# A change to a kernel

A Trainium2 kernel in Tile. Each change is traced through the code before it is run; then its result is given, and at the end why.

## The inputs

From the reference program:

~~~python
D_MODEL = 1024
BATCH = 1
SEQ = 1024
DEPTH = 2
MIX_WIDTH = D_MODEL
A_WIDTH = MIX_WIDTH // 2
B_WIDTH = MIX_WIDTH - A_WIDTH
A_HEADS = 4
A_V_HEAD = A_WIDTH // A_HEADS
A_QK_HEAD = A_V_HEAD // 2
B_HEAD = 64
B_Q_HEADS = B_WIDTH // B_HEAD
B_KV_HEADS = 2
B_REP = B_Q_HEADS // B_KV_HEADS
GRID_W = 64
ROPE_THETA = 10000.0
NUM_BUCKETS = 32
MAX_DISTANCE = 128
Q_BLOCK = 128
EPS = 1e-6
SPLIT_SIZES = [A_WIDTH, A_WIDTH, A_WIDTH, A_WIDTH,
               B_WIDTH, B_KV_HEADS * B_HEAD, B_KV_HEADS * B_HEAD, B_WIDTH]
IN_COLS = sum(SPLIT_SIZES)
SPLIT_POINTS = [int(v) for v in np.cumsum(SPLIT_SIZES)[:-1]]
kernel_name = "hymba_diffattn_gqa_axialrope_encoder"
_drawn_inputs = setup_inputs
def setup_inputs(seed: int = 0) -> dict:
    key = jax.random.key(seed)
    ks = jax.random.split(key, 10)
    f32 = jnp.float32
    x = jax.random.normal(ks[0], (BATCH, SEQ, D_MODEL), f32)
    rel_bias = 0.5 * jax.random.normal(ks[1], (NUM_BUCKETS, A_HEADS), f32)
    pre_norm_g = 1.0 + 0.05 * jax.random.normal(ks[2], (DEPTH, D_MODEL), f32)
    w_in = jax.random.normal(ks[3], (DEPTH, D_MODEL, IN_COLS), f32) * D_MODEL ** -0.5
    diff_lambda = 0.1 * jax.random.normal(ks[4], (DEPTH, 4, A_QK_HEAD), f32)
    diff_subln_g = 1.0 + 0.05 * jax.random.normal(ks[5], (DEPTH, A_V_HEAD), f32)
    q_norm_g = 1.0 + 0.05 * jax.random.normal(ks[6], (DEPTH, B_HEAD), f32)
    k_norm_g = 1.0 + 0.05 * jax.random.normal(ks[7], (DEPTH, B_HEAD), f32)
    w_out = jax.random.normal(ks[8], (DEPTH, MIX_WIDTH, D_MODEL), f32) * MIX_WIDTH ** -0.5
    post_norm_g = 1.0 + 0.05 * jax.random.normal(ks[9], (DEPTH, D_MODEL), f32)
    return {"x": x, "rel_bias": rel_bias, "pre_norm_g": pre_norm_g, "w_in": w_in,
            "diff_lambda": diff_lambda, "diff_subln_g": diff_subln_g,
            "q_norm_g": q_norm_g, "k_norm_g": k_norm_g, "w_out": w_out,
            "post_norm_g": post_norm_g}
def setup_inputs(seed=0):
    import zlib
    import numpy as np
    out = dict(_drawn_inputs(seed))
    spreads = {}
    factors = {'q_norm_g': 8.0, 'k_norm_g': 8.0}
    for name, (base, spread) in spreads.items():
        noise = np.random.default_rng([zlib.crc32(name.encode()), seed]).standard_normal(out[name].shape)
        drawn = base * np.exp(spread * noise) if base else spread * noise
        out[name] = __import__('jax').numpy.asarray(drawn.astype(out[name].dtype))
    for name, factor in factors.items():
        out[name] = (out[name] * factor).astype(out[name].dtype)
    return out
~~~

## The kernel

This version passes the check below. Parts that the changes do not touch are left out, as marked.

~~~python
import math
from contextlib import ExitStack
import concourse.bass as bass
import concourse.tile as tile
from concourse import mybir
from concourse.masks import make_identity
from concourse._compat import with_exitstack
F32 = mybir.dt.float32
F32R = mybir.dt.float32r
AF = mybir.ActivationFunctionType
ALU = mybir.AluOpType
AX = mybir.AxisListType
PSUM = bass.MemoryType.PSUM
DRAM = bass.MemoryType.DRAM
P = 128
S = 1024
D = 1024
NT = 8
# ... lines 19 to 26 stand in the diff
C_AQ, C_AK, C_AV, C_AG, C_BQ, C_BK, C_BG = 0, 512, 1024, 1536, 2048, 2560, 2816
@with_exitstack
# ... lines 29 to 34 stand in the diff
    sb = pool("sb", bufs=1)
    sm = pool("sm", bufs=1)
    ps = pool("ps", bufs=1, space=PSUM)
    dr = pool("dr", bufs=1, space=DRAM)
    uid = [0]
    def nm(p):
        uid[0] += 1
        return f"{p}{uid[0]}"
    def h_tile(shape, dt=F32):
        return sb.tile(shape, dt, tag="h", name=nm("h"), bufs=10)
    def w_tile(shape, dt=F32R):
        return sb.tile(shape, dt, tag="w", name=nm("w"), bufs=8)
    def e_tile(shape=(P, 1024), dt=F32):
        return sb.tile(list(shape), dt, tag="e", name=nm("e"), bufs=6)
    def y_tile(shape=(P, D), dt=F32):
        return sb.tile(list(shape), dt, tag="y", name=nm("y"), bufs=8)
    def o_tile(shape=(P, 512)):
        return sb.tile(list(shape), F32, tag="o", name=nm("o"), bufs=2)
    def s_tile(n=1, tag="s", bufs=12):
        return sm.tile([P, n], F32, tag=f"{tag}{n}", name=nm("s"), bufs=bufs)
    def ps_s(shape=(P, 1024), dt=F32):
        return ps.tile(list(shape), dt, tag="S", name=nm("pS"), bufs=2)
    def ps_t(shape=(P, 512), dt=F32):
        return ps.tile(list(shape), dt, tag="T", name=nm("pT"), bufs=2)
    def ps_o():
        return ps.tile([P, 512], F32, tag="O", name=nm("pO"), bufs=2)
    def d_tile(shape, name):
        return dr.tile(shape, F32, tag=name, name=name)
    def f(t):
        return t.bitcast(F32)
    def bcast_row(row, n):
        return row.broadcast_to([P, n])
# ... lines 67 to 99 stand in the diff
        per = 2048 // n
        for k0 in range(0, NK, per):
            raw = h_tile([P, per, n])
            hi = w_tile([P, per, n])
            lo = w_tile([P, per, n])
            step = per // 2
            for q in range(2):
                r0 = (k0 + q * step) * P
# ... lines 108 to 122 stand in the diff
            a, b = k // 4, k % 4
            mm3(dst, h[0][a][:, b, c0:c0 + P], h[1][a][:, b, c0:c0 + P], w[0][k], w[1][k], k)
    def mm_col(dst, h, w, cb):
        cs = slice(cb * P, cb * P + P)
        for k in range(NK):
            a, b = k // 4, k % 4
            mm3(dst, w[0][k][:, cs], w[1][k][:, cs], h[0][a][:, b, :], h[1][a][:, b, :], k)
    rep_d = d_tile([4, P, 2048], "rep_d")
    def build_bias_rows():
        rbT = s_tile(4, "rbT", 1)
        nc.sync.dma_start(rbT[:32], rel_bias)
        line_d = d_tile([4, 2048], "line_d")
        for j in range(2):
            oh = e_tile()
            nc.sync.dma_start(oh[:32], onehot[:, j * 1024:j * 1024 + 1024])
# ... lines 138 to 146 stand in the diff
    def prep(l):
        lam_init = 0.8 - 0.6 * math.exp(-0.3 * l)
        gsub = cst.tile([P, P], F32, tag="gsub", name=f"gsub{l}")
        neglam = cst.tile([P, 1], F32, tag="neglam", name=f"neglam{l}")
        tabs = h_tile([P, 4, NT, 64])
        dl = o_tile((P, 4, 64))
        nc.sync.dma_start(dl, diff_lambda[l:l + 1].broadcast_to([P, 4, 64]))
# ... lines 154 to 166 stand in the diff
            g = cst.tile([P, 64], F32, tag="ng", name=nm("ng"))
            gs = cst.tile([P, 64], F32, tag="ngs", name=nm("ngs"))
# ... lines 169 to 178 stand in the diff
    def first_weights(l):
        return load_w(w_in[l], C_BK, 256), load_w(w_in[l], C_BQ)
    def layer(l, hT, w_kv, w_q, tabs, gsub, neglam):
        last = l == DEPTH - 1
        lam_init = 0.8 - 0.6 * math.exp(-0.3 * l)
        wl = w_in[l]
        aq_d = d_tile([4, 64, 4, 1024], f"aq_d{l}")
        ak_d = d_tile([4, 2, P, S], f"ak_d{l}")
        av_d = d_tile([4, P, 2, NT, P], f"av_d{l}")
        bq_d = d_tile([4, P, 4, 512], f"bq_d{l}")
        bk_d = d_tile([P, 2, 2, S], f"bk_d{l}")
        bv_d = d_tile([P, 2, NT, P], f"bv_d{l}")
        ys = [None] * NT
        def gate_post(t, gi, src):
# ... lines 193 to 219 stand in the diff
            kk = e_tile((P, 2, 64))
# ... lines 221 to 229 stand in the diff
            def later():
# ... lines 231 to 255 stand in the diff
                                      f(sq_).rearrange("p (h j) c -> p h j c", j=2)[:, :, j, :])
            return later
        def av_post(t, src):
            sv = e_tile((P, 2, 512), F32R)
            split(sv[:, 0, :], sv[:, 1, :], src)
            for hl in range(2):
                nc.sync.dma_start(av_d[:, :, hl, t, :].rearrange("h p c -> p h c"),
                                  f(sv)[:, hl, :].rearrange("p (h c) -> p h c", c=P))
        queue = []
        def tok_chunk(w, post, n=512, tiles=range(NT), delay=2):
            for j, t in enumerate(tiles):
                pt = ps_o() if j % 2 else ps_s((P, 512))
                mm_tok(pt[:, :n], hT, t, w)
                while len(queue) >= delay:
                    queue.pop(0)()
                more = post(t, pt[:, :n])
                if more:
                    queue.append(more)
        def col_chunk(w, scale, store):
            for cb in range(4):
                pt = ps_s()
                for th in range(2):
                    mm_col(pt[:, th * 512:th * 512 + 512], hT[th], w, cb)
                    if queue and (cb or th):
# ... lines 280 to 287 stand in the diff
            for i in range(2):
                for c in range(2):
                    nc.sync.dma_start(dst[:, :, 2 * i + c, :],
                                      parts[i][c * 64:c * 64 + 64].rearrange("d (t k) -> d t k", k=P))
        def store_k(h, parts):
            for i in range(2):
                nc.sync.dma_start(ak_d[h, i], parts[i])
        lo4, hi4 = range(4), range(4, 8)
        tok_chunk(w_kv, bkv_post, 256, lo4, KD)
        tok_chunk(w_q, bq_post, 512, lo4, QD)
        tok_chunk(w_kv, bkv_post, 256, hi4, KD)
# ... lines 299 to 349 stand in the diff
            q = h_tile([P, 1536], F32R)
            for half in range(2):
                nc.sync.dma_start(f(q)[half * 64:half * 64 + 64, :1024], aq_d[h, :, g, :])
            nc.sync.dma_start(f(q)[:, 1024:], bq_d[h, :, g, :])
            return q
        def load_ak(h):
            K = h_tile([P, 2, S], F32R)
            for i in range(2):
                nc.sync.dma_start(f(K)[i * 64:i * 64 + 64], ak_d[h, i].rearrange("(c p) t -> p c t", p=64))
            T5 = h_tile([P, 1920])
            rows_h = rep_d[h]
            nc.sync.dma_start(T5, bass.AP(tensor=rows_h.tensor, offset=rows_h.offset + 127,
                                          ap=[[2047, P], [1, 1920]]))
            return K, T5
        def load_av(h):
            V = h_tile([P, 2, NT, P], F32R)
            nc.sync.dma_start(f(V), av_d[h])
            return V
        def load_bk(kv):
# ... lines 369 to 508 stand in the diff
            g_pre = e_tile()
            nc.sync.dma_start(g_pre, bcast_row(pre_norm_g[l + 1:l + 2, :], D))
        def mm_out(dst, yT, w):
            for k in range(NK):
                mm3(dst, yT[0][:, k, :], yT[1][:, k, :], w[0][k], w[1][k], k)
        def y_transposed(t):
            if t == NT - 1:
                yT = [e_tile((P, NK, P), F32R) for _ in range(2)]
            else:
                both = h_tile([P, 2, NK, P], F32R)
                yT = [both[:, i] for i in range(2)]
            for kh in range(2):
# ... lines 521 to 527 stand in the diff
        yTs = [y_transposed(0)]
        yn = [None] * NT
        ss = [[None] * NT for _ in range(2)]
        def out_half(nh, t, pY):
            if nh == 0:
# ... lines 533 to 549 stand in the diff
                nc.sync.dma_start(x1_d[rows, :], yn[t])
                prenorm_a(yn[t], g_pre, yn[t], xt)
        w = load_w(w_out[l], 0)
        for t in range(NT):
            pY = ps_o()
            mm_out(pY, yTs[t], w)
            if t + 1 < NT:
                yTs.append(y_transposed(t + 1))
            out_half(0, t, pY)
        w = load_w(w_out[l], 512)
        nxt = None
        if not last:
            nxt = (*first_weights(l + 1), *prep(l + 1))
        hN = []
        for t in range(NT):
            pY = ps_o()
            mm_out(pY, yTs[t], w)
            out_half(1, t, pY)
            finish(t)
            if not last:
                if t in (3, 6):
                    hN.append(new_h(t // 4))
                for u in {3: range(4), 6: (4, 5, 6), 7: (7,)}.get(t, ()):
                    prenorm_b(u, yn[u], hN[-1])
        return hN, nxt
    hT = [new_h(0), new_h(1)]
    given = None
    for t in range(NT):
        xt = y_tile()
        nc.sync.dma_start(xt, x[0, t * P:(t + 1) * P, :])
        if t == 0:
            g0 = e_tile()
            nc.sync.dma_start(g0, bcast_row(pre_norm_g[0:1, :], D))
        if t == 1:
            first = first_weights(0)
        if t == 4:
            given = (*first, *prep(0))
            build_bias_rows()
        ht = e_tile()
        prenorm_a(xt, g0, ht, ht)
        prenorm_b(t, ht, hT[t // 4])
    for l in range(DEPTH):
        hT, given = layer(l, hT, *given)
def _constants():
    import numpy as np
    rel = np.arange(2047) - 1023
    n = np.abs(rel)
    large = 8 + (np.log(np.maximum(n, 1).astype(np.float32) / np.float32(8))
                 / np.float32(math.log(16)) * np.float32(8)).astype(np.int32)
    bucket = np.where(rel > 0, 16, 0) + np.where(n < 8, n, np.minimum(large, 15))
    onehot = np.zeros((32, 2048), np.float32)
    onehot[bucket, np.arange(2047)] = 1.0
    inv = np.float32(10000.0) ** (-np.arange(0, 32, 2, dtype=np.float32) / np.float32(32))
    tok = np.arange(S)
    ang = np.concatenate([(tok // 64).astype(np.float32)[:, None] * inv,
                          (tok % 64).astype(np.float32)[:, None] * inv], axis=1)
    cos, sin = np.cos(ang), np.sin(ang)
    c2 = np.repeat(cos, 2, axis=1)
    s2 = np.stack([-sin, sin], axis=-1).reshape(S, 64)
    rope = np.stack([c2, s2]).reshape(2, NT, P, 64).transpose(2, 0, 1, 3)
    return onehot, np.ascontiguousarray(rope.astype(np.float32))
_INS = ['x', 'rel_bias', 'pre_norm_g', 'w_in', 'diff_lambda', 'diff_subln_g', 'q_norm_g', 'k_norm_g',
        'w_out', 'post_norm_g']
_OUTS = [((1, 1024, 1024), 'float32')]
def kernel(**inputs):
# ... lines 615 to 617 left out
    from concourse import mybir as _mybir
    from concourse.bass_utils import run_bass_kernel_spmd as _run
# ... lines 620 to 624 left out
    arrays, args = {}, []
    for name, a in named.items():
        arrays[f"in_{name}_dram"] = a
        args.append(nc.dram_tensor(f"in_{name}_dram", a.shape, _mybir.dt.from_np(a.dtype), kind="ExternalInput").ap())
    for i, (shape, dtype) in enumerate(_OUTS):
        dt = _mybir.dt.from_np(_np.dtype(dtype))
        args.append(nc.dram_tensor(f"out_{i}_dram", shape, dt, kind="ExternalOutput").ap())
    with _tile.TileContext(nc) as tc:
        hybrid_encoder(tc, *args)
    r = _run(nc, [arrays], core_ids=[0])
    got = tuple(r.results[0][f"out_{i}_dram"] for i in range(len(_OUTS)))
    return got[0]
~~~

## The check

Each version is built for the chip and then run in the instruction-level simulator with its race detector on. The run must end, and the outputs must be finite and agree with the reference within bounds. A version can fail by a data race, a semaphore race, a deadlock, NaN or inf, wrong values, a read of memory that it has not written, or a refusal by the build. The simulator fills memory that was never written with NaN and refuses most reads of bytes that still belong to an earlier tile. Tile gives a tile its slot at its first write; tiles of one tag take their slots in the order in which the code first writes them, while other ready work may be reordered; a deadlock over slots is found when the kernel is built.

## Change 1, to the kernel above

~~~diff
--- before.py
+++ after.py
@@ -19,8 +19,11 @@
 NK = 8
 DEPTH = 2
 EPS = 1e-6
-TD = 3
-PH = ()
+AD = 4
+BD = 2
+CD = 1
+PH = 1
+ORD = ('tensor', 'vector', 'scalar', 'gpsimd')
 YD = 2
 QD = 3
 KD = 3
@@ -29,6 +32,19 @@
 def hybrid_encoder(ctx, tc, x, rel_bias, pre_norm_g, w_in, diff_lambda, diff_subln_g,
                    q_norm_g, k_norm_g, w_out, post_norm_g, onehot, rope, out):
     nc = tc.nc
+    inorder = []
+    class Engine:
+        def __init__(self, eng):
+            self.eng = eng
+        def __getattr__(self, name):
+            fn = getattr(self.eng, name)
+            def call(*args, **kw):
+                ins = fn(*args, **kw)
+                if self.eng in inorder:
+                    tc.keep_in_program_order(ins)
+                return ins
+            return call
+    pe, dve, act, gps = Engine(nc.tensor), Engine(nc.vector), Engine(nc.scalar), Engine(nc.gpsimd)
     def pool(name, **kw):
         return ctx.enter_context(tc.tile_pool(name=name, **kw))
     cst = pool("cst", bufs=1)
@@ -67,33 +83,33 @@
     ident_w = e_tile((P, P))
     make_identity(nc, ident_w)
     identr = cst.tile([P, P], F32R, tag="identr", name="identr")
-    nc.vector.tensor_copy(identr, ident_w)
+    dve.tensor_copy(identr, ident_w)
     ident = f(identr)
     mhalf = cst.tile([P, 16], F32, tag="mhalf", name="mhalf")
-    nc.gpsimd.memset(mhalf, -0.5)
+    gps.memset(mhalf, -0.5)
     x1_d = d_tile([S, D], "x1_d")
     def rpow(dst, src, scale, eps):
         n = src.shape[-1]
-        nc.vector.tensor_scalar(dst, src, scale, eps, ALU.mult, ALU.add)
-        nc.gpsimd.tensor_tensor(dst, dst, mhalf[:, :n], ALU.pow)
+        dve.tensor_scalar(dst, src, scale, eps, ALU.mult, ALU.add)
+        gps.tensor_tensor(dst, dst, mhalf[:, :n], ALU.pow)
     def split(hi, lo, src):
-        nc.scalar.copy(hi, src)
-        nc.vector.tensor_tensor(lo, src, f(hi), ALU.subtract)
+        act.copy(hi, src)
+        dve.tensor_tensor(lo, src, f(hi), ALU.subtract)
     def new_h(th):
         return [[h_tile([P, 4, 512], F32R) for _ in range(2)] for _ in range(2)]
     def prenorm_a(xt, g, ht, junk):
         ss = s_tile()
-        nc.scalar.activation(junk, xt, AF.Square, accum_out=ss)
+        act.activation(junk, xt, AF.Square, accum_out=ss)
         rs = s_tile()
         rpow(rs, ss, 1.0 / D, EPS)
-        nc.vector.scalar_tensor_tensor(ht, xt, rs, g, ALU.mult, ALU.mult)
+        dve.scalar_tensor_tensor(ht, xt, rs, g, ALU.mult, ALU.mult)
     def prenorm_b(t, ht, hT):
         c0 = (t % 4) * P
         for kh in range(2):
             pT = ps_t((P, 4, P))
             for i in range(4):
                 k = kh * 4 + i
-                nc.tensor.transpose(pT[:, i, :], ht[:, k * P:(k + 1) * P], ident)
+                pe.transpose(pT[:, i, :], ht[:, k * P:(k + 1) * P], ident)
             split(hT[0][kh][:, :, c0:c0 + P], hT[1][kh][:, :, c0:c0 + P], pT)
     def load_w(src, c0, n=512):
         his, los = [], []
@@ -108,15 +124,15 @@
                 sl = slice(q * step, q * step + step)
                 nc.sync.dma_start(raw[:, sl, :],
                                   src[r0:r0 + step * P, c0:c0 + n].rearrange("(k p) c -> p k c", p=P))
-                nc.scalar.copy(hi[:, sl, :], raw[:, sl, :])
-                nc.gpsimd.tensor_tensor(lo[:, sl, :], raw[:, sl, :], f(hi[:, sl, :]), ALU.subtract)
+                act.copy(hi[:, sl, :], raw[:, sl, :])
+                gps.tensor_tensor(lo[:, sl, :], raw[:, sl, :], f(hi[:, sl, :]), ALU.subtract)
             his += [hi[:, i, :] for i in range(per)]
             los += [lo[:, i, :] for i in range(per)]
         return his, los
     def mm3(dst, xh, xl, wh, wl, k):
-        nc.tensor.matmul(dst, xh, wh, start=(k == 0), stop=False)
-        nc.tensor.matmul(dst, xh, wl, start=False, stop=False)
-        nc.tensor.matmul(dst, xl, wh, start=False, stop=(k == NK - 1))
+        pe.matmul(dst, xh, wh, start=(k == 0), stop=False)
+        pe.matmul(dst, xh, wl, start=False, stop=False)
+        pe.matmul(dst, xl, wh, start=False, stop=(k == NK - 1))
     def mm_tok(dst, hT, t, w):
         h, c0 = hT[t // 4], (t % 4) * P
         for k in range(NK):
@@ -138,9 +154,9 @@
             pl = ps_s()
             for i in range(2):
                 c = i * 512
-                nc.tensor.matmul(pl[:4, c:c + 512], rbT[:32], oh[:32, c:c + 512], start=True, stop=True)
+                pe.matmul(pl[:4, c:c + 512], rbT[:32], oh[:32, c:c + 512], start=True, stop=True)
             lt = e_tile()
-            nc.vector.tensor_scalar(lt[:4], pl[:4], -1.0, None, ALU.mult)
+            dve.tensor_scalar(lt[:4], pl[:4], -1.0, None, ALU.mult)
             nc.sync.dma_start(line_d[:, j * 1024:j * 1024 + 1024], lt[:4])
         for h in range(4):
             nc.sync.dma_start(rep_d[h], line_d[h:h + 1, :].broadcast_to([P, 2048]))
@@ -154,13 +170,13 @@
         lp = s_tile(2, "lp", 1)
         junk = o_tile((P, 64))
         for j in range(2):
-            nc.vector.tensor_tensor(junk, dl[:, 2 * j, :], dl[:, 2 * j + 1, :], ALU.mult)
-            nc.vector.tensor_reduce(out=lp[:, j:j + 1], in_=junk, axis=AX.X, op=ALU.add)
-        nc.scalar.activation(lp, lp, AF.Exp)
-        nc.vector.tensor_tensor(neglam, lp[:, 1:2], lp[:, 0:1], ALU.subtract)
-        nc.vector.tensor_scalar(neglam, neglam, 1.0, -lam_init, ALU.mult, ALU.add)
+            dve.tensor_tensor(junk, dl[:, 2 * j, :], dl[:, 2 * j + 1, :], ALU.mult)
+            dve.tensor_reduce(out=lp[:, j:j + 1], in_=junk, axis=AX.X, op=ALU.add)
+        act.activation(lp, lp, AF.Exp)
+        dve.tensor_tensor(neglam, lp[:, 1:2], lp[:, 0:1], ALU.subtract)
+        dve.tensor_scalar(neglam, neglam, 1.0, -lam_init, ALU.mult, ALU.add)
         nc.sync.dma_start(gsub, bcast_row(diff_subln_g[l:l + 1, :], P))
-        nc.vector.tensor_scalar(gsub, gsub, 1.0 - lam_init, None, ALU.mult)
+        dve.tensor_scalar(gsub, gsub, 1.0 - lam_init, None, ALU.mult)
         cs_t = e_tile((P, 2, NT, 64))
         nc.sync.dma_start(cs_t, rope)
         for j, gsrc in enumerate((q_norm_g, k_norm_g)):
@@ -169,10 +185,10 @@
             nc.sync.dma_start(g, bcast_row(gsrc[l:l + 1, :], 64))
             g2 = g.rearrange("p (i two) -> p i two", two=2)
             gs2 = gs.rearrange("p (i two) -> p i two", two=2)
-            nc.vector.tensor_copy(gs2[:, :, 0:1], g2[:, :, 1:2])
-            nc.vector.tensor_copy(gs2[:, :, 1:2], g2[:, :, 0:1])
+            dve.tensor_copy(gs2[:, :, 0:1], g2[:, :, 1:2])
+            dve.tensor_copy(gs2[:, :, 1:2], g2[:, :, 0:1])
             for i, gg in ((0, g), (1, gs)):
-                nc.vector.tensor_tensor(tabs[:, 2 * j + i], cs_t[:, i],
+                dve.tensor_tensor(tabs[:, 2 * j + i], cs_t[:, i],
                                         gg.rearrange("p (o c) -> p o c", o=1).broadcast_to([P, NT, 64]),
                                         ALU.mult)
         return tabs, gsub, neglam
@@ -193,27 +209,27 @@
             if ys[t] is None:
                 ys[t] = y_tile()
             dst = ys[t][:, gi * 512:gi * 512 + 512]
-            nc.scalar.activation(dst, src, AF.Silu)
+            act.activation(dst, src, AF.Silu)
             if gi == 0:
                 d4 = dst.rearrange("p (h c) -> p h c", c=P)
                 g4 = gsub.rearrange("p (o c) -> p o c", o=1).broadcast_to([P, 4, P])
-                nc.vector.tensor_tensor(d4, d4, g4, ALU.mult)
+                dve.tensor_tensor(d4, d4, g4, ALU.mult)
         def rope_norm(src, t, nh, tab, eps, scale, dst):
             sq = e_tile((P, nh, 64))
-            nc.scalar.activation(sq, src, AF.Square)
+            act.activation(sq, src, AF.Square)
             ms = s_tile(nh, "ms", 3)
-            nc.vector.tensor_reduce(out=ms, in_=sq, axis=AX.X, op=ALU.add)
+            dve.tensor_reduce(out=ms, in_=sq, axis=AX.X, op=ALU.add)
             ta = tabs[:, tab, t:t + 1, :].broadcast_to([P, nh, 64])
             tb = tabs[:, tab + 1, t:t + 1, :].broadcast_to([P, nh, 64])
-            nc.vector.tensor_tensor(dst, src, ta, ALU.mult)
+            dve.tensor_tensor(dst, src, ta, ALU.mult)
             s4 = src.rearrange("p h (i two) -> p h i two", two=2)
             q4 = sq.rearrange("p h (i two) -> p h i two", two=2)
             b4 = tb.rearrange("p h (i two) -> p h i two", two=2)
             for a in range(2):
-                nc.vector.tensor_tensor(q4[:, :, :, a], s4[:, :, :, 1 - a], b4[:, :, :, a], ALU.mult)
-            nc.vector.tensor_tensor(dst, dst, sq, ALU.add)
+                dve.tensor_tensor(q4[:, :, :, a], s4[:, :, :, 1 - a], b4[:, :, :, a], ALU.mult)
+            dve.tensor_tensor(dst, dst, sq, ALU.add)
             rpow(ms, ms, scale, eps)
-            nc.vector.tensor_tensor(dst, dst, ms.rearrange("p (h o) -> p h o", o=1).broadcast_to([P, nh, 64]),
+            dve.tensor_tensor(dst, dst, ms.rearrange("p (h o) -> p h o", o=1).broadcast_to([P, nh, 64]),
                                     ALU.mult)
         def bkv_post(t, src):
             kv = src.rearrange("p (h c) -> p h c", c=64)
@@ -221,9 +237,9 @@
             rope_norm(kv[:, 0:2], t, 2, 2, EPS, 1.0 / 64, kk)
             st = y_tile((P, 2, 2, 2, 64), F32R)
             for dup in range(2):
-                nc.scalar.copy(st[:, :, 0, dup, :], kk)
+                act.copy(st[:, :, 0, dup, :], kk)
             for dup in range(2):
-                nc.vector.tensor_tensor(st[:, :, 1, dup, :], kk, f(st[:, :, 0, 0, :]), ALU.subtract)
+                dve.tensor_tensor(st[:, :, 1, dup, :], kk, f(st[:, :, 0, 0, :]), ALU.subtract)
             sv = e_tile((P, 2, 2, 64), F32R)
             split(sv[:, :, 0, :], sv[:, :, 1, :], kv[:, 2:4])
             nc.sync.dma_start(bv_d[:, :, t, :], f(sv).rearrange("p h a c -> p h (a c)"))
@@ -231,25 +247,25 @@
                 pk = ps_t((P, 4, P), F32R)
                 for hh in range(2):
                     for hl in range(2):
-                        nc.tensor.transpose(pk[:, hh * 2 + hl, :],
+                        pe.transpose(pk[:, hh * 2 + hl, :],
                                             st[:, hh, hl].rearrange("p a c -> p (a c)"), identr)
                 sk = y_tile((P, 4, P), F32R)
-                nc.scalar.copy(sk, f(pk))
+                act.copy(sk, f(pk))
                 nc.sync.dma_start(bk_d[:, :, :, t * P:(t + 1) * P].rearrange("p a b c -> p (a b) c"), f(sk))
             return later
         def bq_post(t, src):
             qq = e_tile((P, 8, 64))
             rope_norm(src.rearrange("p (h c) -> p h c", c=64), t, 8, 0, 64 * EPS, 1.0, qq)
             st = y_tile((P, 8, 2, 64), F32R)
-            nc.scalar.copy(st[:, :, 0, :], qq)
-            nc.gpsimd.tensor_tensor(st[:, :, 1, :], qq, f(st[:, :, 0, :]), ALU.subtract)
+            act.copy(st[:, :, 0, :], qq)
+            gps.tensor_tensor(st[:, :, 1, :], qq, f(st[:, :, 0, :]), ALU.subtract)
             def later():
                 sq_ = y_tile((P, 8, P), F32R)
                 for hh in range(2):
                     pq = ps_t((P, 4, P), F32R)
                     for i in range(4):
-                        nc.tensor.transpose(pq[:, i, :], st[:, hh * 4 + i].rearrange("p a c -> p (a c)"), identr)
-                    nc.scalar.copy(sq_[:, hh * 4:hh * 4 + 4, :], f(pq))
+                        pe.transpose(pq[:, i, :], st[:, hh * 4 + i].rearrange("p a c -> p (a c)"), identr)
+                    act.copy(sq_[:, hh * 4:hh * 4 + 4, :], f(pq))
                 c0 = (t % 2) * P
                 for j in range(2):
                     nc.sync.dma_start(bq_d[:, :, t // 2, j * 256 + c0:j * 256 + c0 + P].rearrange("h p c -> p h c"),
@@ -280,8 +296,8 @@
                         queue.pop(0)()
                 hi = e_tile(dt=F32R)
                 lo = e_tile(dt=F32R)
-                nc.scalar.activation(hi, pt, AF.Copy, scale=scale)
-                nc.vector.scalar_tensor_tensor(lo, pt, scale, f(hi), ALU.mult, ALU.subtract)
+                act.activation(hi, pt, AF.Copy, scale=scale)
+                dve.scalar_tensor_tensor(lo, pt, scale, f(hi), ALU.mult, ALU.subtract)
                 store(cb, (f(hi), f(lo)))
         def store_q(h, parts):
             dst = aq_d[h].rearrange("d g (t x k) -> d (g t) x k", t=2, x=4)
@@ -299,51 +315,192 @@
         tok_chunk(w_q, bq_post, 512, hi4, QD)
         col_chunk(load_w(wl, C_AQ), -0.125, store_q)
         col_chunk(load_w(wl, C_AK), 1.0, store_k)
+        inorder[:] = [nc.tensor]
         tok_chunk(load_w(wl, C_AV), av_post)
         tok_chunk(load_w(wl, C_AG), lambda t, s: gate_post(t, 0, s))
         tok_chunk(load_w(wl, C_BG), lambda t, s: gate_post(t, 1, s))
-        av_parts, trans, late = [], [], []
-        def tick():
-            for i, (n, fn) in enumerate(late):
-                late[i] = (n - 1, fn)
-            while late and late[0][0] <= 0:
-                late.pop(0)[1]()
-        def step(unit, out=None):
-            more = unit()
-            tick()
-            ready = bool(av_parts)
-            while len(trans) >= TD:
-                trans.pop(0)()
-            if ready:
-                av_parts.pop(0)()
-            def run():
-                more()
-                if out:
-                    av_parts.extend(out)
-            trans.append(run)
-        def flush():
-            while trans or av_parts or late:
-                tick()
-                if trans:
-                    trans.pop(0)()
-                if av_parts:
-                    av_parts.pop(0)()
-        def transpose_probs(e, aT, qi, pool_halves=()):
+        now = [0]
+        trans, parts, later_q = [], [], []
+        def after(delay, fn, mid=False):
+            later_q.append((now[0] + delay, mid, fn))
+        def run_later(mid):
+            due = [q for q in later_q if q[0] <= now[0] and q[1] == mid]
+            later_q[:] = [q for q in later_q if q not in due]
+            due = [q[2] for q in due]
+            for fn in due:
+                fn()
+        def transpose_unit(e, aT, qi, pool_half):
             c0 = qi * P
+            rest = []
             for kh in range(2):
                 pT = ps_t((P, 4, P))
                 for i in range(4):
                     k = kh * 4 + i
-                    nc.tensor.transpose(pT[:, i, :], e[:, k * P:(k + 1) * P], ident)
+                    pe.transpose(pT[:, i, :], e[:, k * P:(k + 1) * P], ident)
                 hi = aT[0][:, kh * 4:kh * 4 + 4, c0:c0 + P]
                 lo = aT[1][:, kh * 4:kh * 4 + 4, c0:c0 + P]
-                if kh in pool_halves:
+                if kh == pool_half:
                     full = e[:, kh * 512:kh * 512 + 512].rearrange("p (k c) -> p k c", c=P)
-                    nc.scalar.copy(full, pT)
-                    nc.vector.tensor_copy(hi, full)
-                    nc.gpsimd.tensor_tensor(lo, full, f(hi), ALU.subtract)
+                    act.copy(full, pT)
+                    def fin(hi=hi, lo=lo, full=full):
+                        dve.tensor_copy(hi, full)
+                        gps.tensor_tensor(lo, full, f(hi), ALU.subtract)
                 else:
-                    split(hi, lo, pT)
+                    act.copy(hi, pT)
+                    def fin(hi=hi, lo=lo, pT=pT):
+                        dve.tensor_tensor(lo, pT, f(hi), ALU.subtract)
+                rest.append(fin)
+            return rest
+        def tick(item, nxt):
+            rest = []
+            if trans and trans[0][0] <= now[0]:
+                rest = trans.pop(0)[1]()
+            if item:
+                item[0]()
+            run_later(True)
+            if nxt:
+                nxt()
+            if parts:
+                parts.pop(0)()
+            if item:
+                item[1]()
+            for fn in rest:
+                fn()
+            run_later(False)
+            now[0] += 1
+        def a_items(q, K, T5, t, qi, aT, r0, out):
+            bias = T5[:, 896 - P * t:896 - P * t + 1024]
+            es = [None, None]
+            sums = s_tile(2, "asum", 4)
+            items = []
+            for c in range(2):
+                def scores(c=c, box=[]):
+                    pS = ps_s()
+                    for i in range(2):
+                        x0 = qi * 512 + i * 256 + c * P
+                        for kh in range(2):
+                            n = slice(kh * 512, kh * 512 + 512)
+                            pe.matmul(pS[:, n], q[:, x0:x0 + P], K[:, c, n], start=(i == 0), stop=(i == 1))
+                    return pS
+                def reduce(pS, c=c):
+                    es[c] = e_tile()
+                    m = s_tile()
+                    dve.tensor_tensor_reduce(out=es[c], in0=pS, in1=bias, op0=ALU.add, op1=ALU.min,
+                                             scale=1.0, scalar=3.0e38, accum_out=m)
+                    return m
+                def expo(pS, m, c=c):
+                    act.activation(es[c], es[c], AF.Exp, bias=m, scale=-1.0, accum_out=sums[:, c:c + 1])
+                    if c == 1:
+                        after(CD, combine)
+                items.append((scores, reduce, expo))
+            def combine():
+                rec = s_tile(2, "arec", 4)
+                dve.reciprocal(rec, sums)
+                cc = s_tile()
+                dve.scalar_tensor_tensor(cc, sums[:, 0:1], neglam, rec[:, 1:2], ALU.mult, ALU.mult)
+                dve.tensor_copy(r0[:, qi:qi + 1], rec[:, 0:1])
+                a, b = es
+                gps.tensor_scalar(b, b, cc, 0.0, ALU.mult, ALU.add)
+                gps.tensor_tensor(a, a, b, ALU.add)
+                def go():
+                    return transpose_unit(a, aT, qi, None) + [lambda: parts.extend(out or [])]
+                trans.append((now[0] + AD, go))
+            return items
+        def a_out(h, g, V, aT, r0):
+            box = []
+            def part(i):
+                if i == 0:
+                    box.append(ps_o())
+                pO = box[0][:, 0:256]
+                for k in (2 * i, 2 * i + 1):
+                    pe.matmul(pO, V[:, 0, k, :], aT[0][:, k, :], start=(k == 0), stop=False)
+                    pe.matmul(pO, V[:, 0, k, :], aT[1][:, k, :], start=False, stop=False)
+                    pe.matmul(pO, V[:, 1, k, :], aT[0][:, k, :], start=False, stop=(k == NK - 1))
+                if i == 3:
+                    after(0, lambda: finish(box[0]))
+            def finish(pO):
+                oT = o_tile((P, 256))
+                act.copy(oT, pO[:, 0:256])
+                p4 = pO[:, 256:512].rearrange("p (q c) -> p q c", c=P)
+                ms = s_tile(2, "oms", 3)
+                yv = [ys[g * 2 + qi][:, h * P:(h + 1) * P] for qi in range(2)]
+                def norm():
+                    for qi in range(2):
+                        pe.transpose(p4[:, qi, :], oT[:, qi * P:(qi + 1) * P], ident)
+                    for qi in range(2):
+                        act.activation(oT[:, :P], p4[:, qi, :], AF.Square, accum_out=ms[:, qi:qi + 1])
+                    after(1, gate, True)
+                def gate():
+                    for qi in range(2):
+                        dve.tensor_tensor(yv[qi], p4[:, qi, :], yv[qi], ALU.mult)
+                    fr = s_tile(2, "ofr", 3)
+                    gps.tensor_tensor(fr, r0, r0, ALU.mult)
+                    gps.tensor_tensor(ms, ms, fr, ALU.mult)
+                    gps.tensor_scalar(ms, ms, 1.0 / P, EPS, ALU.mult, ALU.add)
+                    gps.tensor_tensor(ms, ms, mhalf[:, :2], ALU.pow)
+                    gps.tensor_tensor(fr, ms, r0, ALU.mult)
+                    for qi in range(2):
+                        gps.tensor_scalar(yv[qi], yv[qi], fr[:, qi:qi + 1], 0.0, ALU.mult, ALU.add)
+                after(1, norm)
+            return [lambda i=i: part(i) for i in range(4)]
+        def b_items(q, K, j, qi, bT, sr, out):
+            es = []
+            def scores():
+                pS = ps_s()
+                x0 = 1024 + j * 256 + qi * P
+                for i in range(2):
+                    for kh in range(2):
+                        n = slice(kh * 512, kh * 512 + 512)
+                        pe.matmul(pS[:, n], q[:, x0:x0 + P], K[:, i, n], start=(i == 0), stop=(i == 1))
+                return pS
+            def reduce(pS):
+                m = s_tile()
+                dve.tensor_reduce(out=m, in_=pS, axis=AX.X, op=ALU.max, negate=True)
+                return m
+            def expo(pS, m):
+                e = e_tile()
+                act.activation(e, pS, AF.Exp, bias=m, scale=1.0, accum_out=sr[:, j * 2 + qi:j * 2 + qi + 1])
+                def go():
+                    return transpose_unit(e, bT[j], qi, PH) + [lambda: parts.extend(out or [])]
+                trans.append((now[0] + BD, go))
+            return [(scores, reduce, expo)]
+        def b_out(hp, g, BV, bT, sr):
+            kv = hp // 2
+            box, halves = [], []
+            def part(j, i):
+                if not halves:
+                    halves.append(o_tile((P, 256)))
+                if i == 0:
+                    box.append(ps_o())
+                pO = box[j][:, 0:256]
+                for k in range(4 * i, 4 * i + 4):
+                    pe.matmul(pO, BV[:, kv, k, :], bT[j][0][:, k, :], start=(k == 0), stop=False)
+                    pe.matmul(pO, BV[:, kv, k, :], bT[j][1][:, k, :], start=False, stop=(k == NK - 1))
+                if i == 1:
+                    after(0, lambda: finish(j, box[j], halves[0]))
+            def finish(j, pO, oT):
+                mine = slice(j * 64, j * 64 + 64)
+                other = slice(64 - j * 64, 128 - j * 64)
+                act.copy(oT[mine], pO[other, 0:256])
+                def add():
+                    dve.tensor_tensor(oT[mine], oT[mine], pO[mine, 0:256], ALU.add)
+                    if j == 1:
+                        dve.reciprocal(sr, sr)
+                        after(0, back)
+                after(1, add, True)
+                p4 = pO[:, 256:512].rearrange("p (q c) -> p q c", c=P)
+                def back():
+                    for qi in range(2):
+                        pe.transpose(p4[:, qi, :], oT[:, qi * P:(qi + 1) * P], ident)
+                    after(1, store, True)
+                def store():
+                    for qi in range(2):
+                        for jj in range(2):
+                            c0 = 512 + hp * P + jj * 64
+                            yv = ys[g * 2 + qi][:, c0:c0 + 64]
+                            dve.scalar_tensor_tensor(yv, p4[:, qi, jj * 64:jj * 64 + 64],
+                                                     sr[:, jj * 2 + qi:jj * 2 + qi + 1], yv, ALU.mult, ALU.mult)
+            return [[lambda j=j, i=i: part(j, i) for i in range(2)] for j in range(2)]
         def new_probs():
             return [w_tile([P, NK, 256]) for _ in range(2)]
         def load_q(h, g):
@@ -369,140 +526,55 @@
             K = h_tile([P, 2, S], F32R)
             nc.sync.dma_start(f(K), bk_d[:, kv])
             return K
-        def a_unit(q, K, T5, t, qi, aT, r0):
-            bias = T5[:, 896 - P * t:896 - P * t + 1024]
-            es = []
-            sums = s_tile(2, "asum", 4)
-            for c in range(2):
-                pS = ps_s()
-                for i in range(2):
-                    x0 = qi * 512 + i * 256 + c * P
-                    for kh in range(2):
-                        n = slice(kh * 512, kh * 512 + 512)
-                        nc.tensor.matmul(pS[:, n], q[:, x0:x0 + P], K[:, c, n], start=(i == 0), stop=(i == 1))
-                e = e_tile()
-                m = s_tile()
-                nc.vector.tensor_tensor_reduce(out=e, in0=pS, in1=bias, op0=ALU.add, op1=ALU.min,
-                                               scale=1.0, scalar=3.0e38, accum_out=m)
-                nc.scalar.activation(e, e, AF.Exp, bias=m, scale=-1.0, accum_out=sums[:, c:c + 1])
-                es.append(e)
-            rec = s_tile(2, "arec", 4)
-            nc.vector.reciprocal(rec, sums)
-            cc = s_tile()
-            nc.vector.scalar_tensor_tensor(cc, sums[:, 0:1], neglam, rec[:, 1:2], ALU.mult, ALU.mult)
-            nc.vector.tensor_copy(r0[:, qi:qi + 1], rec[:, 0:1])
-            a, b = es
-            nc.gpsimd.tensor_scalar(b, b, cc, 0.0, ALU.mult, ALU.add)
-            nc.gpsimd.tensor_tensor(a, a, b, ALU.add)
-            return lambda: transpose_probs(a, aT, qi)
-        def a_out(h, g, V, aT, r0):
-            box = []
-            def part(i):
-                if i == 0:
-                    box.append(ps_o())
-                pO = box[0][:, 0:256]
-                for k in range(4 * i, 4 * i + 4):
-                    nc.tensor.matmul(pO, V[:, 0, k, :], aT[0][:, k, :], start=(k == 0), stop=False)
-                    nc.tensor.matmul(pO, V[:, 0, k, :], aT[1][:, k, :], start=False, stop=False)
-                    nc.tensor.matmul(pO, V[:, 1, k, :], aT[0][:, k, :], start=False, stop=(k == NK - 1))
-                if i == 1:
-                    finish(box[0])
-            def finish(pO):
-                oT = o_tile((P, 256))
-                nc.scalar.copy(oT, pO[:, 0:256])
-                p4 = pO[:, 256:512].rearrange("p (q c) -> p q c", c=P)
-                for qi in range(2):
-                    nc.tensor.transpose(p4[:, qi, :], oT[:, qi * P:(qi + 1) * P], ident)
-                ms = s_tile(2, "oms", 3)
-                for qi in range(2):
-                    nc.scalar.activation(oT[:, :P], p4[:, qi, :], AF.Square, accum_out=ms[:, qi:qi + 1])
-                fr = s_tile(2, "ofr", 3)
-                nc.vector.tensor_tensor(fr, r0, r0, ALU.mult)
-                nc.vector.tensor_tensor(ms, ms, fr, ALU.mult)
-                nc.vector.tensor_scalar(ms, ms, 1.0 / P, EPS, ALU.mult, ALU.add)
-                nc.gpsimd.tensor_tensor(ms, ms, mhalf[:, :2], ALU.pow)
-                def write():
-                    nc.vector.tensor_tensor(fr, ms, r0, ALU.mult)
-                    for qi in range(2):
-                        yv = ys[g * 2 + qi][:, h * P:(h + 1) * P]
-                        nc.vector.scalar_tensor_tensor(yv, p4[:, qi, :], fr[:, qi:qi + 1], yv, ALU.mult, ALU.mult)
-                late.append((YD, write))
-            return [lambda i=i: part(i) for i in range(2)]
-        def b_unit(q, K, j, qi, aT, sr):
-            pS = ps_s()
-            x0 = 1024 + j * 256 + qi * P
-            for kh in range(2):
-                n = slice(kh * 512, kh * 512 + 512)
-                nc.tensor.matmul(pS[:, n], q[:, x0:x0 + P], K[:, 0, n], start=True, stop=False)
-                nc.tensor.matmul(pS[:, n], q[:, x0:x0 + P], K[:, 1, n], start=False, stop=True)
-            m = s_tile()
-            nc.vector.tensor_reduce(out=m, in_=pS, axis=AX.X, op=ALU.max, negate=True)
-            e = e_tile()
-            nc.scalar.activation(e, pS, AF.Exp, bias=m, scale=1.0, accum_out=sr[:, j * 2 + qi:j * 2 + qi + 1])
-            return lambda: transpose_probs(e, aT, qi, PH)
-        def b_out(hp, g, BV, aTs, sr):
-            kv = hp // 2
-            box = []
-            def part(j, i):
-                if not box:
-                    box.extend([ps_o(), o_tile((P, 256))])
-                pO = box[0][:, j * 256:j * 256 + 256]
-                for k in range(4 * i, 4 * i + 4):
-                    nc.tensor.matmul(pO, BV[:, kv, k, :], aTs[j][0][:, k, :], start=(k == 0), stop=False)
-                    nc.tensor.matmul(pO, BV[:, kv, k, :], aTs[j][1][:, k, :], start=False, stop=(k == NK - 1))
-                if i == 1:
-                    finish(j, *box)
-            def finish(j, pO, oT):
-                mine = slice(j * 64, j * 64 + 64)
-                other = slice(64 - j * 64, 128 - j * 64)
-                cols = slice(j * 256, j * 256 + 256)
-                nc.scalar.copy(oT[mine], pO[other, cols])
-                nc.vector.tensor_tensor(oT[mine], oT[mine], pO[mine, cols], ALU.add)
-                if j == 0:
-                    return
-                nc.vector.reciprocal(sr, sr)
-                p4 = pO[:, 0:256].rearrange("p (q c) -> p q c", c=P)
-                for qi in range(2):
-                    nc.tensor.transpose(p4[:, qi, :], oT[:, qi * P:(qi + 1) * P], ident)
-                for qi in range(2):
-                    for jj in range(2):
-                        c0 = 512 + hp * P + jj * 64
-                        yv = ys[g * 2 + qi][:, c0:c0 + 64]
-                        nc.vector.scalar_tensor_tensor(yv, p4[:, qi, jj * 64:jj * 64 + 64],
-                                                       sr[:, jj * 2 + qi:jj * 2 + qi + 1], yv, ALU.mult, ALU.mult)
-            return [[lambda j=j, i=i: part(j, i) for i in range(2)] for j in range(2)]
-        q_next = load_q(0, 0)
-        ak_next = load_ak(0)
-        BK = load_bk(0)
-        BV = None
-        for h in range(4):
-            KA, T5 = ak_next
-            VA = load_av(h)
-            if h == 0:
-                BV = h_tile([P, 2, NT, P], F32R)
-                nc.sync.dma_start(f(BV), bv_d)
-            if h == 2:
-                BK = load_bk(1)
-            for g in range(4):
-                q = q_next
-                if (h, g) != (3, 3):
-                    q_next = load_q(h + (g + 1) // 4, (g + 1) % 4)
-                if g == 0 and h < 3:
-                    ak_next = load_ak(h + 1)
-                aT = new_probs()
-                bT = [None, None]
-                r0 = s_tile(2, "r0", 4)
-                sr = s_tile(4, "sr", 4)
-                a_parts = a_out(h, g, VA, aT, r0)
-                b_parts = b_out(h, g, BV, bT, sr)
-                step(lambda: a_unit(q, KA, T5, g * 2, 0, aT, r0))
-                for j in range(2):
-                    bT[j] = new_probs()
-                    for qi in range(2):
-                        step(lambda: b_unit(q, BK, j, qi, bT[j], sr), b_parts[j] if qi else None)
-                    if j == 0:
-                        step(lambda: a_unit(q, KA, T5, g * 2 + 1, 1, aT, r0), a_parts)
-        flush()
+        state = {"q": load_q(0, 0), "ak": load_ak(0), "bk": load_bk(0)}
+        def all_items():
+            for h in range(4):
+                KA, T5 = state["ak"]
+                VA = load_av(h)
+                if h == 0:
+                    state["bv"] = h_tile([P, 2, NT, P], F32R)
+                    nc.sync.dma_start(f(state["bv"]), bv_d)
+                if h == 2:
+                    state["bk"] = load_bk(1)
+                BK, BV = state["bk"], state["bv"]
+                for g in range(4):
+                    q = state["q"]
+                    if (h, g) != (3, 3):
+                        state["q"] = load_q(h + (g + 1) // 4, (g + 1) % 4)
+                    if g == 0 and h < 3:
+                        state["ak"] = load_ak(h + 1)
+                    aT = new_probs()
+                    bT = [None, None]
+                    r0 = s_tile(2, "r0", 4)
+                    sr = s_tile(4, "sr", 4)
+                    a_parts = a_out(h, g, VA, aT, r0)
+                    b_parts = b_out(h, g, BV, bT, sr)
+                    yield from a_items(q, KA, T5, g * 2, 0, aT, r0, None)
+                    for j in range(2):
+                        bT[j] = new_probs()
+                        for qi in range(2):
+                            yield from b_items(q, BK, j, qi, bT, sr, b_parts[j] if qi else None)
+                        if j == 0:
+                            yield from a_items(q, KA, T5, g * 2 + 1, 1, aT, r0, a_parts)
+        inorder[:] = [getattr(nc, n) for n in ORD]
+        stream = all_items()
+        ahead = next(stream)
+        held = ahead[0]()
+        while ahead:
+            cur, pS = ahead, held
+            ahead = next(stream, None)
+            got = []
+            def reduce():
+                got.append(cur[1](pS))
+            def expo():
+                cur[2](pS, got[0])
+            def scores():
+                got.append(ahead[0]())
+            tick((reduce, expo), scores if ahead else None)
+            held = got[1] if ahead else None
+        while trans or parts or later_q:
+            tick(None, None)
+        inorder[:] = []
         g_post = e_tile()
         nc.sync.dma_start(g_post, bcast_row(post_norm_g[l:l + 1, :], D))
         if not last:
@@ -521,7 +593,7 @@
                 pT = ps_t((P, 4, P))
                 for i in range(4):
                     k = kh * 4 + i
-                    nc.tensor.transpose(pT[:, i, :], ys[t][:, k * P:(k + 1) * P], ident)
+                    pe.transpose(pT[:, i, :], ys[t][:, k * P:(k + 1) * P], ident)
                 sl = slice(kh * 4, kh * 4 + 4)
                 split(yT[0][:, sl, :], yT[1][:, sl, :], pT)
             return yT
@@ -533,17 +605,17 @@
                 yn[t] = y_tile()
             j = o_tile()
             ss[nh][t] = s_tile(1, "oss", 12)
-            nc.scalar.activation(j, pY, AF.Square, accum_out=ss[nh][t])
-            nc.scalar.copy(yn[t][:, nh * 512:nh * 512 + 512], pY)
+            act.activation(j, pY, AF.Square, accum_out=ss[nh][t])
+            act.copy(yn[t][:, nh * 512:nh * 512 + 512], pY)
         def finish(t):
             rows = slice(t * P, (t + 1) * P)
             xt = e_tile()
             nc.sync.dma_start(xt, x[0, rows, :] if l == 0 else x1_d[rows, :])
             rs = s_tile()
-            nc.vector.tensor_tensor(rs, ss[0][t], ss[1][t], ALU.add)
+            dve.tensor_tensor(rs, ss[0][t], ss[1][t], ALU.add)
             rpow(rs, rs, 1.0 / D, EPS)
-            nc.vector.scalar_tensor_tensor(yn[t], yn[t], rs, g_post, ALU.mult, ALU.mult)
-            nc.vector.tensor_tensor(yn[t], yn[t], xt, ALU.add)
+            dve.scalar_tensor_tensor(yn[t], yn[t], rs, g_post, ALU.mult, ALU.mult)
+            dve.tensor_tensor(yn[t], yn[t], xt, ALU.add)
             if last:
                 nc.sync.dma_start(out[0, rows, :], yn[t])
             else:
~~~

### Trace

1. The hunks in order.
 - Constants: `TD` goes; `AD, BD, CD, PH, ORD` come; `PH` changes from `()` to `1`.
 - `Engine` wrappers `pe, dve, act, gps` forward each call and, if the engine is in `inorder`, pass the instruction to `tc.keep_in_program_order`.
 - Prologue, projections and epilogue: the same calls through wrappers.
 - Attention: `step/flush` become `tick`, with `trans`, `parts`, `later_q`. Units become items (scores, reduce, expo). Tags touched: S, T, O (2 buffers each), e (6), w (8), o (2), h (10), small tiles.
 - `a_out` splits into 4 parts and moves work to GpSimd; `b_out` takes one O tile per `j`, with transposes in columns 256:512.
 - The driver runs a lazy generator one item ahead.

2. Names. Is anything removed still read? `TD`, `late`, `step` and `flush` were used only in removed code. `pe, dve, act, gps` are defined before any use. In the driver, `reduce` fills `got[0]`, `scores` fills `got[1]`, and `expo` reads `got[0]`; `tick` calls `item[0]`, `nxt`, `item[1]` in that order. On the last item `nxt` is None and `held` becomes None. `j`, `qi`, `c` are parameters or defaults, so no late binding occurs. `b_items` receives the list `bT` and reads `bT[j]`, set by the generator before that item. The names close. The definition of `keep_in_program_order` is not printed.

3. The schedule. A group has eight items: a0c0, a0c1, b00, b01, a1c0, a1c1, b10, b11, at ticks 0 to 7. `combine` runs at the end of ticks 2 and 6 and appends with due 6 and 10; b items append with due n+2. At tick 2 b00 (due 4) is appended before a0 (due 6); b01 (due 5) waits behind a0. Pops: b00 at 4, a0 at 6, b01 at 7, b10 at 8, a1 at 10, b11 at 11, then again eight later. The queue does not grow.

4. Parts, one per tick. `parts.extend` is the last entry of `rest`, so parts start the tick after. Group 0: b0 at 8, 9; a at 11 to 14; b1 at 15, 16. Group 1: b0 at 17, 18; a at 19 to 22; b1 at 23, 24. Group 2: b0 at 25, 26. Eight parts in eight ticks: it holds steady. Are probabilities complete before use? b01 at 7 fills columns 128:256 of `bT[0]`, parts from 8; a1 fills `aT` at 10, parts from 11. Yes.

5. w tag: do 8 slots, four pairs, suffice with in-order engines? Lifetimes: bT0 4–9, aT 6–14, bT1 8–16, bT0' 12–18, aT' 14–22, bT1' 16–24, bT0'' 20–26, aT'' 22, bT1'' 24. At tick 14 the transposes precede the last part of aT, so aT, bT1, bT0', aT' are live: four pairs. At tick 16: bT1, bT0', aT', bT1': four. At 22: aT', bT1', bT0'', aT'': four. At 24: bT1', bT0'', aT'', bT1'': four. Exactly full, and no new pair needs a release that comes later in the code. Even fixed rotation closes: bT1' at 16 takes the pair of aT, ended at 14. The C_BG weights are read by matmuls ahead of these in PE order.

6. e tag, 6 slots. Tick 6 is the fullest: a0c0 (transposed at the start of that tick), b01, a1c0, a1c1, and the new b10: five. a0c1 ended in `combine` at 2 and b00 at the end of 4. Tick 10 mirrors it with five. Closed.

7. PSUM. S: at tick n, `pS_n` is read by reduce and, for b, by `expo`, while scores n+1 fill the other; `pS_{n-1}` had its last read in tick n-1. T: a unit takes both buffers, and the deferred `fin` readers run at the end of the same tick, before the next pop. O: b0 8–10; a 11–16 (`gate`, mid); b1 15–18 (`store`, mid); b0' 17–19 (`add`, mid); a' from 19. At 17 a has been released at 16, so b1 and b0' hold both. At 19 `run_later(True)` precedes the part, so b0' has had its last reader, and b1 ended at 18. At 23: a' and b1'. Two always suffice. Banks: S 2×2, T 2, O 2, eight as before.

8. Can transposes into columns 256:512 damage the sum in 0:256 of the same bank? The Trainium skill's PSUM page says a first-matmul flag clears only bits, over the whole bank, and keeps data. All accumulation in 0:256 ends at the last part; `norm` and `back` come after `finish`. In `a_out` `act.copy` has already read 0:256; in `b_out` `add` reads it first, and the transposes depend on `oT`, which `add` writes. Nothing accumulates afterwards. The bank-collision rule is met by Tile serialising two engines on a tile's bank.

9. o tag, 2 slots. b's `oT` is first written at the end of 9 and last read in `back` at 17; a's 14–15; b' from 18; a' 22–23; b' ends at 25, b'' begins at 26. Two at most.

10. h tag, 10 slots. The generator advances to h=1 only after the scores of item h0 g3 b11 were emitted (`held`), so the K, T5 and older q of head 0 have no later readers. Live: VA0, KA1, T5_1, q, BK, BV, then VA1, q_next, KA2, T5_2: ten. At g=1 the new q takes the slot of the finished one. At h=2, BK1 replaces BK0, whose last score is already emitted: ten again. It fits, with no later release needed.

11. Small tiles. `r0` lives 2–16 with the next from 10, `sr` 2–18: inside 4 buffers. `sums` is written by both expos before `combine`. `ms` is written by `norm` and used in `gate` one tick on: inside 3. `reciprocal(sr)` at 17 follows the four accumulations at 2, 3, 6, 7. Its readers in `store` follow at 18.

12. Values of the a path. Before: y·p4·(ms·r0). Now VectorE forms `p4 * yv`, then GpSimd multiplies by `fr = ms*r0`, with `ms` scaled, shifted and raised by -0.5 as before. The same product. Four parts cover k = 0..7, start at k=0, stop at k=7. The two b parts cover 0–3 and 4–7.

13. Operand legality. Do the GpSimd additions touch PSUM? `fr`, `ms`, `r0`, `yv`, `mhalf`, `full` and `lo` are all SBUF; the PSUM read of `p4` stays on VectorE. For `PH = 1`, `act.copy(full, pT)` overwrites columns 512:1024 of `e` after the kh=1 transposes, and no later transpose reads them; `hi` and `lo` are then formed from the fp32 copy, the same split.

14. Could forced order make a cycle? Each wrapped engine's order is the code order, every data dependency points backward, and steps 5 to 10 found every slot release earlier in the code than its demand. The callbacks also end: `after(0, back)` registered mid-tick runs in `run_later(False)` of that tick, and the final loop drains `trans`, `parts` and `later_q`. No cycle appears.

15. Weighing. No fault was found. The riskiest new access is the first write of a probability pair under a full w tag at ticks 14 and 16; it closes because `parts.pop(0)()` runs the last reader of the fifth-oldest pair at least one tick before. What remains open is the unseen ordering method of the builder. The forecast is a pass.

Verdict before the run: it passes the check (chance of passing: 83 in 100).

### Result

The version passed the check.

## Why change 1 passed

A near version deadlocked:

~~~text
DeadlockException: Deadlock detected!
Tile ng1320_7235 (needed by I-7237, InstDMACopy from kernel.py::185) is waiting for a slot of tag 'ng' of pool 'cst' (bufs=1); all of that tag's slots are held by ng1318_7228.
Tile pO422_2871 (needed by I-2873, InstMatmult from kernel.py::42) is waiting for a slot of tag 'O' of pool 'ps' (bufs=2); all of that tag's slots are held by pO354_2591, pO380_2684.
Tile h528_3393 (needed by I-3394, InstDMACopy from kernel.py::525) is waiting for a slot of tag 'h' of pool 'sb' (bufs=10); all of that tag's slots are held by h307_2448, h308_2451, h309_2453, h310_2455, h311_2457, h313_2463, h314_2466, h359_2612, h414_2855, h471_3124.
[cut]
~~~

From that version to this one (the hunks that bear on the fault; 5 others are left out):

~~~diff
--- before.py
+++ after.py
@@ -20,9 +20,9 @@
 DEPTH = 2
 EPS = 1e-6
-AD = 3
+AD = 4
 BD = 2
 CD = 1
-PH = None
-ORD = True
+PH = 1
+ORD = ('tensor', 'vector', 'scalar', 'gpsimd')
 YD = 2
 QD = 3
@@ -321,9 +322,10 @@
         now = [0]
         trans, parts, later_q = [], [], []
-        def after(delay, fn):
-            later_q.append((now[0] + delay, fn))
-        def run_later():
-            due = [fn for n, fn in later_q if n <= now[0]]
-            later_q[:] = [(n, fn) for n, fn in later_q if n > now[0]]
+        def after(delay, fn, mid=False):
+            later_q.append((now[0] + delay, mid, fn))
+        def run_later(mid):
+            due = [q for q in later_q if q[0] <= now[0] and q[1] == mid]
+            later_q[:] = [q for q in later_q if q not in due]
+            due = [q[2] for q in due]
             for fn in due:
                 fn()
@@ -356,4 +358,5 @@
             if item:
                 item[0]()
+            run_later(True)
             if nxt:
                 nxt()
@@ -364,5 +367,5 @@
             for fn in rest:
                 fn()
-            run_later()
+            run_later(False)
             now[0] += 1
         def a_items(q, K, T5, t, qi, aT, r0, out):
@@ -401,8 +404,5 @@
                 gps.tensor_tensor(a, a, b, ALU.add)
                 def go():
-                    rest = transpose_unit(a, aT, qi, None)
-                    if out:
-                        parts.extend(out)
-                    return rest
+                    return transpose_unit(a, aT, qi, None) + [lambda: parts.extend(out or [])]
                 trans.append((now[0] + AD, go))
             return items
@@ -418,28 +418,28 @@
                     pe.matmul(pO, V[:, 1, k, :], aT[0][:, k, :], start=False, stop=(k == NK - 1))
                 if i == 3:
-                    after(1, lambda: finish(box[0]))
+                    after(0, lambda: finish(box[0]))
             def finish(pO):
                 oT = o_tile((P, 256))
                 act.copy(oT, pO[:, 0:256])
                 p4 = pO[:, 256:512].rearrange("p (q c) -> p q c", c=P)
+                ms = s_tile(2, "oms", 3)
+                yv = [ys[g * 2 + qi][:, h * P:(h + 1) * P] for qi in range(2)]
                 def norm():
                     for qi in range(2):
                         pe.transpose(p4[:, qi, :], oT[:, qi * P:(qi + 1) * P], ident)
-                    ms = s_tile(2, "oms", 3)
                     for qi in range(2):
                         act.activation(oT[:, :P], p4[:, qi, :], AF.Square, accum_out=ms[:, qi:qi + 1])
+                    after(1, gate, True)
+                def gate():
+                    for qi in range(2):
+                        dve.tensor_tensor(yv[qi], p4[:, qi, :], yv[qi], ALU.mult)
                     fr = s_tile(2, "ofr", 3)
-                    def power():
-                        dve.tensor_tensor(fr, r0, r0, ALU.mult)
-                        dve.tensor_tensor(ms, ms, fr, ALU.mult)
-                        dve.tensor_scalar(ms, ms, 1.0 / P, EPS, ALU.mult, ALU.add)
-                        gps.tensor_tensor(ms, ms, mhalf[:, :2], ALU.pow)
-                        def write():
-                            dve.tensor_tensor(fr, ms, r0, ALU.mult)
-                            for qi in range(2):
-                                yv = ys[g * 2 + qi][:, h * P:(h + 1) * P]
-                                dve.scalar_tensor_tensor(yv, p4[:, qi, :], fr[:, qi:qi + 1], yv, ALU.mult, ALU.mult)
-                        after(YD, write)
-                    after(1, power)
+                    gps.tensor_tensor(fr, r0, r0, ALU.mult)
+                    gps.tensor_tensor(ms, ms, fr, ALU.mult)
+                    gps.tensor_scalar(ms, ms, 1.0 / P, EPS, ALU.mult, ALU.add)
+                    gps.tensor_tensor(ms, ms, mhalf[:, :2], ALU.pow)
+                    gps.tensor_tensor(fr, ms, r0, ALU.mult)
+                    for qi in range(2):
+                        gps.tensor_scalar(yv[qi], yv[qi], fr[:, qi:qi + 1], 0.0, ALU.mult, ALU.add)
                 after(1, norm)
             return [lambda i=i: part(i) for i in range(4)]
@@ -462,45 +462,43 @@
                 act.activation(e, pS, AF.Exp, bias=m, scale=1.0, accum_out=sr[:, j * 2 + qi:j * 2 + qi + 1])
                 def go():
-                    rest = transpose_unit(e, bT[j], qi, PH)
-                    if out:
-                        parts.extend(out)
-                    return rest
+                    return transpose_unit(e, bT[j], qi, PH) + [lambda: parts.extend(out or [])]
                 trans.append((now[0] + BD, go))
             return [(scores, reduce, expo)]
         def b_out(hp, g, BV, bT, sr):
             kv = hp // 2
-            box = []
+            box, halves = [], []
             def part(j, i):
-                if not box:
-                    box.extend([ps_o(), o_tile((P, 256))])
-                pO = box[0][:, j * 256:j * 256 + 256]
+                if not halves:
+                    halves.append(o_tile((P, 256)))
+                if i == 0:
+                    box.append(ps_o())
+                pO = box[j][:, 0:256]
                 for k in range(4 * i, 4 * i + 4):
                     pe.matmul(pO, BV[:, kv, k, :], bT[j][0][:, k, :], start=(k == 0), stop=False)
                     pe.matmul(pO, BV[:, kv, k, :], bT[j][1][:, k, :], start=False, stop=(k == NK - 1))
                 if i == 1:
-                    after(1, lambda: finish(j, *box))
+                    after(0, lambda: finish(j, box[j], halves[0]))
             def finish(j, pO, oT):
                 mine = slice(j * 64, j * 64 + 64)
                 other = slice(64 - j * 64, 128 - j * 64)
-                cols = slice(j * 256, j * 256 + 256)
-                act.copy(oT[mine], pO[other, cols])
+                act.copy(oT[mine], pO[other, 0:256])
                 def add():
-                    dve.tensor_tensor(oT[mine], oT[mine], pO[mine, cols], ALU.add)
+                    dve.tensor_tensor(oT[mine], oT[mine], pO[mine, 0:256], ALU.add)
                     if j == 1:
-                        after(1, write)
-                after(1, add)
-                def write():
-                    dve.reciprocal(sr, sr)
-                    p4 = pO[:, 0:256].rearrange("p (q c) -> p q c", c=P)
+                        dve.reciprocal(sr, sr)
+                        after(0, back)
+                after(1, add, True)
+                p4 = pO[:, 256:512].rearrange("p (q c) -> p q c", c=P)
+                def back():
                     for qi in range(2):
                         pe.transpose(p4[:, qi, :], oT[:, qi * P:(qi + 1) * P], ident)
-                    def store():
-                        for qi in range(2):
-                            for jj in range(2):
-                                c0 = 512 + hp * P + jj * 64
-                                yv = ys[g * 2 + qi][:, c0:c0 + 64]
-                                dve.scalar_tensor_tensor(yv, p4[:, qi, jj * 64:jj * 64 + 64],
-                                                         sr[:, jj * 2 + qi:jj * 2 + qi + 1], yv, ALU.mult, ALU.mult)
-                    after(1, store)
+                    after(1, store, True)
+                def store():
+                    for qi in range(2):
+                        for jj in range(2):
+                            c0 = 512 + hp * P + jj * 64
+                            yv = ys[g * 2 + qi][:, c0:c0 + 64]
+                            dve.scalar_tensor_tensor(yv, p4[:, qi, jj * 64:jj * 64 + 64],
+                                                     sr[:, jj * 2 + qi:jj * 2 + qi + 1], yv, ALU.mult, ALU.mult)
             return [[lambda j=j, i=i: part(j, i) for i in range(2)] for j in range(2)]
         def new_probs():
~~~

The rule is slot reuse under forced order: a tile that needs a slot must not depend on a release that the kept order puts behind the waiting instruction. It comes from the code and the message.

The tight tag is `O` (`bufs=2`). In the near version `b_out` kept one tile for both halves (`if not box:`), and both finishes waited a tick or more. Counted by hand with `AD = 3`: the b tile lives ticks 6–18; the a tile 9–17, through `norm`, `power` and `after(YD, write)`. The next group's first b part comes at tick 15, before either release. The b tile's transposes sit behind that matmul on TensorE; the a tile's `write` sits behind a VectorE reduce whose scores also come after it. The message fits: pO422's matmul waits while pO354 and pO380 hold both slots. Which group it was is likely the first such crossing. The waits on h528 and ng1320 are likely consequences.

Here `box.append(ps_o())` per half, `after(0, ...)`, and mid-tick `gate`, `add` and `store` give b0 8–10, a 11–16, b1 15–18, next b0 17–19, next a from 19. At 17 the next b0 finds a released by `gate` at 16, and at 19 the next a finds b1 released by `store` at 18. So two tiles always suffice.

On a chip. No chip run of this version is shown, and a pass in the simulator leaves that open.

The trace in hindsight. The forecast was right, and its reasons close the real risk. Step 7 decided it: its recount of `O` (8–10, 11–16, 15–18, 17–19) is correct; at tick 19 the release that counts is that of b1 at 18, which the step also names. Steps 3 and 4, which feed it, also recount correctly. Step 15 ranks the full `w` tag as riskiest, while the near version's message shows `O` stuck. Steps 2 and 14 rest on the unprinted `keep_in_program_order`; the pass settles that doubt for this build.

To carry over. When a software-pipelined Tile kernel is made to keep program order, list each two-slot PSUM tile's first write and last reader by tick, and check that every new tile's first write comes after a release in that order.
